# A change to a kernel

A Trainium2 kernel in Tile for eight cores. Each change is traced through the code before it is run; then its result is given, and at the end why.

## The inputs

From the reference program:

~~~python
D_MODEL = 1024
BATCH = 1
SEQ = 256
DEPTH = 2
GRID_W = 64
CTX_LEN = 256
N_BRANCH = 4
BRANCH_WIDTH = 256
POOL_WIDTH = 256
POOL_GROUPS = 4
POOL_GROUP_DIM = POOL_WIDTH // POOL_GROUPS
POOL_WINDOWS = (2, 4, 8, 16)
NA_HEADS = 4
NA_HEAD_DIM = 64
NA_WIDTH = NA_HEADS * NA_HEAD_DIM
NA_ROWS = 8
NA_COLS = 16
DIFF_HEADS = 4
DIFF_HEAD_DIM = 32
DIFF_QK_WIDTH = DIFF_HEADS * 2 * DIFF_HEAD_DIM
DIFF_V_WIDTH = DIFF_HEADS * 2 * DIFF_HEAD_DIM
MLA_HEADS = 4
MLA_NOPE_DIM = 64
MLA_ROPE_DIM = 32
MLA_V_DIM = 64
MLA_Q_RANK = 256
MLA_KV_RANK = 128
FFN_HIDDEN = 2816
N_ADA = 9
ROPE_BASE = 10000.0
Q_BLOCK = 128
NORM_EPS = 1e-6
NEG_INF = -1e30
MIX_SPLITS = (POOL_WIDTH, NA_WIDTH, NA_WIDTH, NA_WIDTH, DIFF_QK_WIDTH, DIFF_QK_WIDTH, DIFF_V_WIDTH, MLA_Q_RANK, MLA_KV_RANK, MLA_ROPE_DIM, N_BRANCH * D_MODEL)
MIX_IN_WIDTH = sum(MIX_SPLITS)
kernel_name = 'hybrid_pool_na_diff_mla_dit_block'
~~~

The reference program's inputs, by name, type and shape, before any split over the cores:

~~~text
x: bfloat16 [1, 256, 1024]
c: bfloat16 [1, 1024]
ctx: bfloat16 [1, 256, 1024]
c_ctx: bfloat16 [1024]
ada_w: bfloat16 [2, 1024, 9216]
ada_b: bfloat16 [2, 9216]
norm_g: bfloat16 [2, 3, 1024]
ffn_w_in: bfloat16 [2, 2, 1024, 5632]
ffn_w_out: bfloat16 [2, 2, 2816, 1024]
mix_w_in: bfloat16 [2, 1024, 6304]
pool_w: bfloat16 [2, 4, 64, 64]
pool_scale: bfloat16 [2, 256]
na_rpb: bfloat16 [2, 4, 15, 31]
diff_lambda: bfloat16 [2, 4, 32]
diff_subln_g: bfloat16 [2, 64]
mla_q_norm_g: bfloat16 [2, 256]
mla_kv_norm_g: bfloat16 [2, 128]
mla_w_qb: bfloat16 [2, 256, 384]
mla_w_kvb: bfloat16 [2, 128, 512]
branch_w_out: bfloat16 [2, 4, 256, 1024]
mix_w_out: bfloat16 [2, 1024, 1024]
final_norm_g: bfloat16 [1024]
~~~

## The kernel

This version passes the check below. Parts that the changes do not touch are left out, as marked.

~~~python
import math
import numpy as np
import ml_dtypes
import concourse.bass as bass
from concourse import mybir
BF = mybir.dt.bfloat16
F16 = mybir.dt.float16
F32 = mybir.dt.float32
I32 = mybir.dt.int32
ACT = mybir.ActivationFunctionType
ALU = mybir.AluOpType
AX = mybir.AxisListType
G8 = [list(range(8))]
ALL = ("core_a", "core_b", "hbm")
HEAD = ("core_b", "hbm")
LAT, CTX, HA, HB = 0, 1, 2, 3
# ... lines 17 to 31 left out
def _constants():
# ... lines 33 to 52 left out
    rope = np.stack([cos, sin], 1)
# ... lines 54 to 68 left out
def kernel(tc, ins, outs):
# ... lines 70 to 77 left out
    pid = nc.partition_id()
    half = pid // 4
    from contextlib import ExitStack
    with ExitStack() as st:
        wp = st.enter_context(tc.sbuf_pool(name="wp", bufs=1))
        ap_ = st.enter_context(tc.sbuf_pool(name="actp", bufs=1))
        pp = st.enter_context(tc.psum_pool(name="pp", bufs=8))
        dp = st.enter_context(tc.tile_pool(name="dp", bufs=1, space=bass.MemoryType.DRAM))
        def ps(shape, dt=F32):
            return pp.tile(shape, dt, tag="ps", name="ps")
# ... lines 88 to 90 left out
        def wload(dst, src, depth=2):
            i = nc.sync.dma_start(out=dst, in_=src)
            if len(chain) >= depth:
                tc.add_manual_dep(i.ins, chain[-depth].ins.name, SYNC, reason="few bulk loads in flight")
            chain.append(i)
            if pacing[0]:
                paced.append(i)
        def pump(k):
            for _ in range(min(k, len(paced))):
                tc.add_manual_dep(paced.pop(0).ins, pe_last[0].ins.name, SYNC, reason="load between exchanges")
        pe_last = [None]
# ... lines 102 to 116 left out
        def ada_src(l, lo, n):
            return ins["ada_w"][l, :, :].rearrange("(k p) n -> p k n", p=128)[:, :, bass.ds(pid * n + lo, n)]
        nc.scalar.dma_start(out=xin[:, 0, :], in_=ins["x"][0, :, :])
        adawA = wp.tile([128, 8, 256], BF, name="adawA")
        wload(adawA[:], ada_src(0, 0, 256))
        nc.scalar.dma_start(out=xin[:, 1, :], in_=ins["ctx"][0, :, :])
        nc.sync.dma_start(out=vecB[0:48, :], in_=ins["norm_g"][:, :, :].rearrange("l s (k p) -> (l s k) p", p=128))
        def load_ffn(l, f, between=None):
            wi = wp.tile([128, 8, 2, 352], BF, name=f"wi{l}{f}", tag="wi", bufs=2)
            src = ins["ffn_w_in"][l, f, :, :].rearrange("(k p) n -> p k n", p=128)
            for ab in range(2):
                for k2 in range(2):
                    wload(wi[:, 4 * k2:4 * k2 + 4, ab, :], src[:, 4 * k2:4 * k2 + 4, bass.ds(pid * 352 + ab * 2816, 352)])
            if between:
                between()
            wo = wp.tile([128, 3, 1024], BF, name=f"wo{l}{f}", tag="wo", bufs=2)
            so = ins["ffn_w_out"][l, f, :, :]
            wload(wo[:, 0:2, :], so[0:256, :].rearrange("(k p) n -> p k n", p=128))
            wload(wo[0:96, 2, :], so[256:352, :])
            return wi, wo
# ... lines 137 to 148 stand in the diff
                wload(kqv[:, :, i, 64:128], w[:, :, bass.ds(hd * 64 + o2, 64)], 3)
            qb = wp.tile([128, 2, 96], BF, name=f"wqb{l}", tag="wqb")
# ... lines 151 to 157 stand in the diff
            pw = wp.tile([64, 64], BF, name=f"wpw{l}", tag="wpw")
            wload(pw[:], ins["pool_w"][l, 0, :, :])
            gt = wp.tile([128, 8, 4, 128], BF, name=f"wg{l}", tag="wg")
            for i in range(4):
                wload(gt[:, :, i, :], w[:, :, bass.ds(pid * 128 + 2208 + 1024 * i, 128)])
            bw = wp.tile([64, 4, 4, 128], BF, name=f"wbw{l}", tag="wbw")
            wload(bw[:].rearrange("d i h n -> d (i h) n"),
                  ins["branch_w_out"][l, :, :, :].rearrange("i (h d) n -> d (i h) n", d=64))
            mo = wp.tile([128, 1024], BF, name=f"wmo{l}", tag="wmo")
            wload(mo[:], ins["mix_w_out"][l, :, :])
            d.update(pw=pw, gt=gt, bw=bw, mo=mo)
        W = {}
        adawB = wp.tile([128, 8, 896], BF, name="adawB", tag="adaw")
        def load_adaB():
            for k in range(0, 8, 2):
                wload(adawB[:, k:k + 2, :], ada_src(0, 2048, 896)[:, k:k + 2, :])
        W["f00"] = load_ffn(0, 0, load_adaB)
# ... lines 175 to 187 left out
        rope = wp.tile([128, 2, 256], F16, name="rope")
        ropeq = wp.tile([128, 2, 128], F16, name="ropeq")
# ... lines 190 to 219 left out
        ones = wp.tile([128, 128], BF, name="ones")
        nc.vector.memset(ones[:], 1.0 / 1024)
        epst = wp.tile([128, 32], BF, name="epst")
# ... lines 223 to 225 left out
        on128 = wp.tile([128, 1], BF, name="on128")
        nc.gpsimd.memset(on128[:], 1.0 / 128)
        on256 = wp.tile([128, 1], BF, name="on256")
# ... lines 229 to 248 left out
        gq = wp.tile([128, 4], F32, name="gq")
        gkv = wp.tile([128, 2], F32, name="gkv")
# ... lines 251 to 282 left out
        def rsqrt(shape, x, key):
            y = ap_.tile(shape, F32, tag=key + "y", name="rsy")
            t = ap_.tile(shape, F32, tag=key + "t", name="rst")
            r = ap_.tile(shape, F32, tag=key + "r", name="rsr")
            def fill():
                if pend:
                    pend.pop(0)()
            nc.vector.tensor_scalar(out=y[:].bitcast(I32), in0=x.bitcast(I32), scalar1=-0.5, scalar2=MAGIC,
                                    op0=ALU.mult, op1=ALU.add)
            fill()
            nc.vector.tensor_tensor(out=t[:], in0=y[:], in1=x, op=ALU.mult)
            fill()
            nc.vector.tensor_tensor(out=t[:], in0=t[:], in1=y[:], op=ALU.mult)
            fill()
            nc.vector.scalar_tensor_tensor(out=t[:], in0=t[:], scalar=RB, in1=t[:], op0=ALU.add, op1=ALU.mult)
            fill()
            nc.vector.scalar_tensor_tensor(out=r[:], in0=t[:], scalar=RA, in1=y[:], op0=ALU.add, op1=ALU.mult)
            return r
# ... lines 301 to 307 left out
        def ada_mm(w, n, key):
# ... lines 309 to 315 left out
            with tc.collective(replica_groups=G8, shared_outs=[every[:]], sems=1, stream="ada") as cc:
                inc = cc.remote_dma_broadcast_einops(every[:], mine[:], remote_sem=cc.sems[0], repeat="R p j s -> S p R j s")
                cc.wait_inc(cc.sems[0], inc, acquire=[every[:]])
# ... lines 319 to 343 left out
        sn = ["lat", "ctx", "lat", "ctx"]
        TK = [32, 32, 16, 16]
        MD = [0, 1, 0, 0]
        def buf(t, name, n, dt, bufs=1):
# ... lines 348 to 350 left out
        def send_part(t, part):
            rv = buf(t, "rv", 64, F16).rearrange("p (r n) -> p r n", r=8)
            with tc.collective(replica_groups=G8, shared_outs=[rv], sems=1, stream=sn[t]) as cc:
                inc = cc.remote_dma_broadcast_einops(rv, part.rearrange("p s k f -> p s (k f)"),
                                                     remote_sem=cc.sems[0], rearrange="R p S f -> S p R f")
                cc.wait_inc(cc.sems[0], inc, acquire=[rv])
# ... lines 357 to 366 left out
        def step_R(t, rv, l, s, loads=0):
            p = ps([128, 8, TK[t]])
            for r in range(8):
                pe_last[0] = nc.tensor.matmul(p[:].rearrange("p k f -> p (k f)"), lhsT=ident, rhs=rv[:, r, :], start=r == 0, stop=r == 7)
            pump(loads)
            hn = buf(t, "h", 8, F32, 2).rearrange("p (k f) -> p k f", k=8)
            nc.vector.tensor_tensor(out=hn, in0=h[t], in1=p[:], op=ALU.add)
            h[t] = hn
            square(t)
            scaled(t, vB[:, 48:56] if l == 2 else mods[l, 3 * s + 1][:, :, MD[t]])
# ... lines 377 to 393 left out
        def step_T(t, l, s):
            return gather_u(t, normed(t, mods[l, 3 * s][:, :, MD[t]]))
        def gather_u(t, xn):
            u = buf(t, "u", 64, F16).rearrange("p (r k f) -> p r k f", r=8, k=8)
            with tc.collective(replica_groups=G8, shared_outs=[u], sems=1, stream=sn[t]) as cc:
                inc = cc.remote_dma_broadcast_einops(u, xn, remote_sem=cc.sems[0], repeat="R p k f -> S p R k f")
                cc.wait_inc(cc.sems[0], inc, acquire=[u])
            return u
        def evac_part(part, ct, p, gate, t):
            g = gate[:, ct, MD[t]:MD[t] + 1]
            dst = part[:, :, ct, :]
            src = p.rearrange("p (s f) -> p s f", s=8)
            if ct & 2:
                nc.scalar.activation(out=dst, in_=src, func=ACT.Copy, scale=g)
            else:
                nc.vector.tensor_scalar(out=dst, in0=src, scalar1=g, scalar2=None, op0=ALU.mult)
        def warmup(n):
            p = ps([128, 512])
            for _ in range(n):
                nc.tensor.matmul(p[:], lhsT=ident, rhs=warmsrc[:], start=True, stop=True)
        def ffn(t, l, f, u):
# ... lines 415 to 436 left out
            gate = mods[l, 6 * f + 2]
            part = buf(t, "part", 64, F16).rearrange("p (s k f) -> p s k f", s=8, k=8)
            for hf in range(2):
                if hf == 0:
                    pa = [ps([128, 2, n]) for _ in range(2)]
                    dst = [pa[0][:, 0, :], pa[0][:, 1, :], pa[1][:, 0, :], pa[1][:, 1, :]]
                    order = [(m, c) for m in range(3) for c in range(4)]
                    first = (0, 2)
                else:
                    pa = [ps([128, 2, n]), ps([128, n]), ps([128, n])]
                    dst = [pa[0][:, 0, :], pa[0][:, 1, :], pa[1][:], pa[2][:]]
                    order = [(m, c) for c in range(4) for m in range(3)]
                    first = (0, 2, 3)
                for m, c in order:
                    mm = 128 if m < 2 else 96
                    ct = hf * 4 + c
                    nc.tensor.matmul(dst[c], lhsT=wo[0:mm, m, ct * 128:(ct + 1) * 128], rhs=hid[0:mm, m, :],
                                     start=m == 0 and c in first, stop=m == 2, skip_group_check=True)
                for c in (0, 2, 1, 3):
                    evac_part(part, hf * 4 + c, dst[c], gate, t)
                if hf == 1:
                    rvs[t] = send_part(t, part)
                yield
# ... lines 460 to 518 stand in the diff
            ta = ap_.tile([128, n], F32, tag=key + "ta", name="ta")
            tb = ap_.tile([128, n], F32, tag=key + "tb", name="tb")
            nc.vector.tensor_tensor(out=ta[64:128], in0=x[64:128], in1=table[64:128, 0, :], op=ALU.mult)
            nc.vector.tensor_tensor(out=tb[64:128], in0=p2[64:128], in1=table[64:128, 1, :], op=ALU.mult)
            nc.vector.tensor_tensor(out=x[64:128], in0=ta[64:128], in1=tb[64:128], op=ALU.add)
        nc_last = [None]
        dve_last = [None]
        def gates(t, l, u, M):
            w = W[f"m{l}"]
            tg = M["tg"] = ap_.tile([128, 4, 256], F32, tag=f"tg{t}", name="tg")
            for i2 in range(2):
                p = ps([128, 2, 256])
                for i in range(2):
                    for k in range(8):
                        nc_last[0] = nc.tensor.matmul(p[:, i, :], lhsT=w["gt"][:, k, i2 * 2 + i, :], rhs=u[:, :, k, :], start=k == 0, stop=k == 7)
                    if i == 0:
# ... lines 535 to 590 stand in the diff
            p2 = ps([96, n])
            nc.tensor.matmul(p2[64:96], lhsT=perm[64:96, 64:96], rhs=x[64:96], start=True, stop=True)
            ta = ap_.tile([128, n], F32, tag=key + "ta", name="ta")
            tb = ap_.tile([128, n], F32, tag=key + "tb", name="tb")
            nc.vector.tensor_tensor(out=ta[64:96], in0=x[64:96], in1=table[64:96, 0, :], op=ALU.mult)
            nc.vector.tensor_tensor(out=tb[64:96], in0=p2[64:96], in1=table[64:96, 1, :], op=ALU.mult)
            nc.vector.tensor_tensor(out=y[64:96], in0=ta[64:96], in1=tb[64:96], op=ALU.add)
        class Softmax:
            def __init__(self, parts, nk, row=None):
                self.nk, self.row = nk, row
                self.p = ps([128, 512])
                for lo, mms in parts:
                    for i, (a, b) in enumerate(mms):
                        nc.tensor.matmul(self.p[:, lo:lo + 256], lhsT=a, rhs=b, start=i == 0, stop=i == len(mms) - 1)
                nm = ap_.tile([128, 1], F32, tag="nm", name="nm", bufs=4)
                nc.vector.reduce_max(out=nm[:], in_=self.p[:, 0:nk], axis=AX.X, negate=True)
                if row is not None:
                    nr = ap_.tile([128, 1], F32, tag="nmr", name="nmr", bufs=4)
                    nc.vector.tensor_tensor(out=nr[:], in0=nm[:], in1=row, op=ALU.mult)
                    nm = nr
                self.P = ap_.tile([128, 512], F16, tag="P", name="P", bufs=4)
                self.sm = ap_.tile([128, 1], F32, tag="sm", name="sm", bufs=4)
                nc.scalar.activation(out=self.P[:, 0:nk], in_=self.p[:, 0:nk], func=ACT.Exp, bias=nm[:],
                                     scale=1.0 if row is None else row, accum_out=self.sm[:])
            def fin(self, factor=None):
                r = ap_.tile([128, 1], F32, tag="rs", name="rs", bufs=4)
                nc.vector.reciprocal(out=r[:], in_=self.sm[:])
                self.d = ap_.tile([128, 128], F16, tag="diag", name="diag", bufs=4)
                if factor is None:
                    nc.vector.tensor_scalar(out=self.d[:], in0=ident16[:], scalar1=r[:], scalar2=None, op0=ALU.mult)
                else:
                    nc.vector.tensor_scalar(out=self.d[:], in0=ident16[:], scalar1=r[:], scalar2=factor, op0=ALU.mult, op1=ALU.mult)
        def pt(Ps, nk, ev):
            n = nk // 128
            p = ps([128, 4, 128])
            for kt in range(n):
                for i, (P, d) in enumerate(Ps):
                    pe_last[0] = nc.tensor.matmul(p[:, kt, :], lhsT=P[:, kt * 128:(kt + 1) * 128], rhs=d[:], start=i == 0, stop=i == len(Ps) - 1)
            PT = ap_.tile([128, 4, 128], F16, tag="PT", name="PT", bufs=3)
            if ev:
                nc.scalar.activation(out=PT[:, 0:n, :], in_=p[:, 0:n, :], func=ACT.Copy)
            else:
                nc.vector.tensor_copy(out=PT[:, 0:n, :], in_=p[:, 0:n, :])
            return PT
        class Attention:
            def __init__(self, t, l, Ms):
# ... lines 637 to 643 stand in the diff
                for i in range(2):
                    nc.tensor.transpose(pu[:, i, :], self.M["upT"][:, i * 128:(i + 1) * 128], ident16[0:64, 0:64])
                self.up = ap_.tile([128, 2, 64], F16, tag="up", name="up")
                nc.vector.tensor_copy(out=self.up[:], in_=pu[:])
            def pool2(self):
                pb = ps([64, 128])
                for i in range(2):
                    nc.tensor.matmul(pb[:], lhsT=self.up[:, i, :], rhs=band[:, i, :], start=i == 0, stop=i == 1)
                self.pl = ap_.tile([64, 128], F16, tag="pl", name="pl")
                nc.vector.tensor_copy(out=self.pl[:], in_=pb[:])
            def pool3(self):
                py = ps([64, 128])
                nc.tensor.matmul(py[:], lhsT=self.w["pw"][:], rhs=self.pl[:], start=True, stop=True)
                nc.vector.tensor_scalar(out=self.y[:, 0, :], in0=py[:], scalar1=vC[0:64, 6 + self.l:7 + self.l], scalar2=None, op0=ALU.mult)
            def scores(self, q, kname, lo, hi, with_bias=False):
                parts = []
                for i, s in enumerate(self.srcs):
                    mms = []
                    if with_bias and s == LAT:
                        mms.append((flip, bias[self.l][:].rearrange("p i j -> p (i j)")))
                    mms.append((q[lo:hi, :], self.Ms[s][kname][lo:hi, :]))
                    parts.append((i * 256, mms))
                return parts
            def vt(self, name, c0, c1):
                return [self.Ms[s][name][:, i, c0:c1] for s in self.srcs for i in range(2)]
            def S(self, job):
                M = self.M
                if job == "na":
                    self.P[job] = Softmax(self.scores(M["qT"], "kT", 0, 64, True), self.nk)
                elif job == "d0":
                    self.P[job] = Softmax(self.scores(M["qT"], "kT", 64, 96), self.nk)
# ... lines 675 to 681 stand in the diff
                self.PT = pt([(self.P[j].P, self.P[j].d) for j in jobs], self.nk, ev)
            def outT(self, vs):
                p = ps([64, 128])
                for kt in range(len(vs)):
                    nc.tensor.matmul(p[:], lhsT=vs[kt], rhs=self.PT[:, kt, :], start=kt == 0, stop=kt == len(vs) - 1)
                return p
            def O(self, job):
                if job == "na":
                    po = self.outT(self.vt("V", 0, 64))
# ... lines 691 to 697 stand in the diff
                    for kt in range(len(vs)):
                        nc.tensor.matmul(po[:], lhsT=self.PT[:, kt, :], rhs=vs[kt], start=kt == 0, stop=kt == len(vs) - 1)
                    junk = ap_.tile([128, 64], F32, tag="junk", name="junk")
                    ss = ap_.tile([128, 1], F32, tag="ss", name="ss")
                    nc.scalar.activation(out=junk[:], in_=po[:], func=ACT.Square, accum_out=ss[:])
                    x = ap_.tile([128, 1], F32, tag="ssx", name="ssx")
                    nc.vector.tensor_scalar(out=x[:], in0=ss[:], scalar1=1.0 / 64, scalar2=1e-6, op0=ALU.mult, op1=ALU.add)
                    r = rsqrt([128, 1], x[:], "rdf")
                    self.on = ap_.tile([128, 64], F16, tag=f"on{self.t}", name="on")
                    nc.vector.tensor_scalar(out=self.on[:], in0=po[:], scalar1=r[:], scalar2=RC, op0=ALU.mult, op1=ALU.mult)
            def post(self):
                pd = ps([64, 128], F16)
                nc.tensor.transpose(pd[:], self.on[:], ident16[:])
# ... lines 711 to 756 stand in the diff
            x = t - HA
            xn = normed(t, None)
            po = [ps([16, 512], F16) for _ in range(2)]
            for k in range(8):
                nc.tensor.transpose(po[k // 4][:, k % 4 * 128:k % 4 * 128 + 128], xn[:, k, :], ident16[:])
            ot = wp.tile([16, 1024], BF, name=f"ot{x}")
            nc.vector.tensor_copy(out=ot[:, 0:512], in_=po[0][:])
            nc.scalar.activation(out=ot[:, 512:1024], in_=po[1][:], func=ACT.Copy)
            fin = wp.tile([128, 1024], BF, name=f"fin{x}")
            with tc.collective(replica_groups=G8, shared_outs=[fin[:]], sems=1, stream=sn[t]) as cc:
                inc = cc.remote_dma_broadcast_einops(fin[:], ot[:], remote_sem=cc.sems[0], repeat="R q f -> S (R q) f")
                cc.wait_inc(cc.sems[0], inc, acquire=[fin[:]])
            nc.sync.dma_start(out=out[0, :, :].rearrange("(r x q) f -> x r q f", x=2, q=16)[x], in_=fin[:])
        u = [None, None]
        enter(LAT)
        square(LAT)
        rL = stats(LAT)
        aev = ada_mm(adawA, 2, "0a")
        pvB = ps([128, 48], BF)
        nc.tensor.transpose(pvB[:], vecB[0:48, :], ident[0:48, 0:48])
        nc.vector.tensor_copy(out=vB[:, 0:48], in_=pvB[:])
        warmup(7)
# ... lines 779 to 791 left out
        def run(g, n=99):
            for _ in range(n):
                if next(g, "end") == "end":
                    return
        for l in range(2):
            last = l == 1
            g = ffn(LAT, l, 0, u[LAT])
            if l == 1:
                run(g, 3)
                step_R(CTX, rvs[CTX], 1, 0, 3)
                run(g, 1)
                u[CTX] = step_T(CTX, 1, 0)
# ... lines 804 to 808 left out
            g = ffn(CTX, l, 0, u[CTX])
            run(g, 3)
            step_R(LAT, rvs[LAT], l, 1, 3)
            run(g, 1)
            u[LAT] = step_T(LAT, l, 1)
            run(g, 2)
            if l == 0:
                small_late()
            run(g)
# ... lines 818 to 872 stand in the diff
            if not last:
# ... lines 874 to 881 stand in the diff
            al.T(["mla"], True)
            if not last:
                ac.S("na")
                ac.pool1()
# ... lines 886 to 919 stand in the diff
            ac.T(["d0", "d1"], False)
            pump(5)
            ac.pool2()
            ac.F("na")
            run(gc, 1)
            ac.O("d")
            ac.T(["na"], True)
            ac.pool3()
            ac.F("mla")
            warmup(2)
            ac.O("na")
            ac.T(["mla"], True)
# ... lines 932 to 939 stand in the diff
            run(zl)
            zc = merge(CTX, l, Ms[1])
            run(zc, 4)
            warmup(3)
            run(zc)
            step_R(LAT, rvs[LAT], l, 2, 3)
            warmup(4)
            u[LAT] = step_T(LAT, l, 2)
            aev = ada_mm(adaw1, 9, "1")
            step_R(CTX, rvs[CTX], l, 2, 3)
            warmup(3)
            g = ffn(LAT, l, 1, u[LAT])
            run(g, 1)
            u[CTX] = step_T(CTX, l, 2)
            run(g)
            ada_fin(1, aev, 9, 0, vB[:, 56:128])
            g = ffn(CTX, l, 1, u[CTX])
            run(g, 3)
            step_R(LAT, rvs[LAT], 1, 0, 3)
            run(g, 1)
            u[LAT] = step_T(LAT, 1, 0)
            run(g)
~~~

## The check

Each version is built for the chip and then run in the instruction-level simulator with its race detector on. The run must end, and the outputs must be finite and agree with the reference within bounds. A version can fail by a data race, a semaphore race, a deadlock, NaN or inf, wrong values, a read of memory that it has not written, or a refusal by the build. The simulator fills memory that was never written with NaN and refuses most reads of bytes that still belong to an earlier tile. Tile gives a tile its slot at its first write; tiles of one tag take their slots in the order in which the code first writes them, while other ready work may be reordered; a deadlock over slots is found when the kernel is built. The race detector takes semaphore waits and drains, with what follows from them, as order. Queue order serves between TensorE's matmuls and transposes, except in the row-tile case below; on another engine it does not order a compute instruction's write after an earlier compute instruction's read, whatever the distance. It also counts as data races, when nothing orders them, two engines on one PSUM bank and 32-partition quadrant, reads included; two matmuls from different row tiles of one tiling mode into one bank and quadrant; and two Pool instructions in which different Q7 cores both read or both write the same 16 partitions, the cores being counted from each operand's start partition. A wait on an engine's compute instruction covers its earlier compute instructions. Most reads of SBUF or PSUM bytes last written under another tensor's name are refused, padding included.

## Change 1, to the kernel above

~~~diff
--- before.py
+++ after.py
@@ -137,12 +137,13 @@
         def load_mix(l, between=None):
             w = ins["mix_w_in"][l, :, :].rearrange("(k p) n -> p k n", p=128)
             hd = pid % 4
-            A = wp.tile([128, 8, 116], BF, name=f"wA{l}", tag="wA")
+            A = wp.tile([128, 8, 128], BF, name=f"wA{l}", tag="wA")
             wload(A[:, :, 0:64], w[:, :, bass.ds(hd * 64, 64)], 4)
-            wload(A[:, :, 64:80], w[:, :, bass.ds(pid * 16 + 1792, 16)], 4)
-            wload(A[:, :, 80:96], w[:, :, bass.ds(pid * 16 + 1920, 16)], 4)
-            wload(A[:, :, 96:112], w[:, :, bass.ds(pid * 16 + 2048, 16)], 4)
-            wload(A[:, :, 112:116], w[:, :, bass.ds(pid * 4 + 2176, 4)], 4)
+            wload(A[:, :, 64:96], w[:, :, 2176:2208], 4)
+            wload(A[:, :, 96:112], w[:, :, bass.ds(pid * 16 + 1792, 16)], 4)
+            wload(A[:, :, 112:128], w[:, :, bass.ds(pid * 16 + 1920, 16)], 4)
+            kvw = wp.tile([128, 8, 128], BF, name=f"wkvw{l}", tag="wkvw")
+            wload(kvw[:], w[:, :, 2048:2176], 4)
             kqv = wp.tile([128, 8, 3, 128], BF, name=f"wkqv{l}", tag="wkqv")
             for i, (o1, o2) in enumerate(((512, 1280), (256, 1024), (768, 1536))):
                 wload(kqv[:, :, i, 0:64], w[:, :, bass.ds(hd * 64 + o1, 64)], 3)
@@ -151,7 +152,7 @@
             wload(qb[:], ins["mla_w_qb"][l, :, :].rearrange("(a p) n -> p a n", a=2), 3)
             kvb = wp.tile([128, 128], BF, name=f"wkvb{l}", tag="wkvb")
             wload(kvb[:], ins["mla_w_kvb"][l, :, :], 3)
-            d = dict(A=A, kqv=kqv, qb=qb, kvb=kvb)
+            d = dict(A=A, kvw=kvw, kqv=kqv, qb=qb, kvb=kvb)
             W[f"m{l}"] = d
             if between:
                 between()
@@ -460,59 +461,69 @@
         rvs = [None] * 4
         def mix_proj(t, l, u, kv_only, M):
             w = W[f"m{l}"]
-            pA = ps([116, 256])
-            for k in range(8):
-                nc.tensor.matmul(pA[:], lhsT=w["A"][:, k, :], rhs=u[:, :, k, :], start=k == 0, stop=k == 7)
-            lt = ap_.tile([52, 256], F16, tag=f"lt{t}", name="lt")
-            nc.scalar.activation(out=lt[:], in_=pA[64:116], func=ACT.Copy)
-            mq = ap_.tile([128, 2, 256], F16, tag=f"mq{t}", name="mq")
-            mkv = ap_.tile([128, 256], F16, tag=f"mkv{t}", name="mkv")
-            kr = ap_.tile([96, 256], F16, tag=f"kr{t}", name="kr")
-            with tc.collective(replica_groups=G8, shared_outs=[mq[:], mkv[:], kr[64:96, :]], sems=1, stream=sn[t]) as cc:
-                inc = 0
+            class P:
+                pass
+            def A():
+                n = 96 if kv_only else 128
+                pA = ps([128, 256])
+                for k in range(8):
+                    nc.tensor.matmul(pA[0:n], lhsT=w["A"][:, k, 0:n], rhs=u[:, :, k, :], start=k == 0, stop=k == 7)
+                if t == LAT:
+                    M["kr"] = ap_.tile([96, 256], F16, tag=f"kr{t}", name="kr")
+                else:
+                    M["km"] = ap_.tile([96, 256], F16, tag=f"km{t}", name="km")
                 if not kv_only:
-                    inc += cc.remote_dma_broadcast_einops(mq[:], lt[0:32, :], remote_sem=cc.sems[0],
-                                                          repeat="R (a p) f -> S (R p) a f", sizes=dict(a=2))
-                inc += cc.remote_dma_broadcast_einops(mkv[:], lt[32:48, :], remote_sem=cc.sems[0], repeat="R p f -> S (R p) f")
-                inc += cc.remote_dma_broadcast_einops(kr[64:96, :], lt[48:52, :], remote_sem=cc.sems[0], repeat="R p f -> S (R p) f")
-                cc.wait_inc(cc.sems[0], inc, acquire=([] if kv_only else [mq[:]]) + [mkv[:], kr[64:96, :]])
-            M["mq"], M["mkv"], M["kr"] = mq, mkv, kr
-            if not kv_only:
-                uh = ap_.tile([128, 8, 128], F16, tag="uh", name="uh")
-                nc.vector.tensor_copy(out=uh[:].rearrange("p k (r f) -> p r k f", f=32), in_=u[:, bass.ds(half * 4, 4), :, :])
-            ua = ap_.tile([128, 8, 256], F16, tag="ua", name="ua")
-            nc.vector.tensor_copy(out=ua[:].rearrange("p k (r f) -> p r k f", f=32), in_=u)
-            if not kv_only:
-                upT = ap_.tile([64, 256], F16, tag=f"upT{t}", name="upT")
-                nc.vector.tensor_copy(out=upT[:], in_=pA[0:64])
-                M["upT"] = upT
-            yield
-            kT = M["kT"] = ap_.tile([128, 256], F16, tag=f"kT{t}", name="kT")
-            pk = ps([128, 256])
-            for k in range(8):
-                pe_last[0] = nc.tensor.matmul(pk[:], lhsT=w["kqv"][:, k, 0, :], rhs=u[:, :, k, :], start=k == 0, stop=k == 7)
-            nc.scalar.activation(out=kT[:], in_=pk[:], func=ACT.Copy)
-            yield
-            if not kv_only:
+                    lt = ap_.tile([32, 256], F16, tag=f"lt{t}", name="lt")
+                    nc.scalar.activation(out=lt[:], in_=pA[96:128], func=ACT.Copy)
+                nc.scalar.activation(out=(M["kr"] if t == LAT else M["km"])[64:96, :], in_=pA[64:96], func=ACT.Copy)
+                if not kv_only:
+                    mq = M["mq"] = ap_.tile([128, 2, 256], F16, tag=f"mq{t}", name="mq")
+                    with tc.collective(replica_groups=G8, shared_outs=[mq[:]], sems=1, stream=sn[t]) as cc:
+                        inc = cc.remote_dma_broadcast_einops(mq[:], lt[:], remote_sem=cc.sems[0],
+                                                             repeat="R (a p) f -> S (R p) a f", sizes=dict(a=2))
+                        cc.wait_inc(cc.sems[0], inc, acquire=[mq[:]])
+                    upT = M["upT"] = ap_.tile([64, 256], F16, tag=f"upT{t}", name="upT")
+                    nc.vector.tensor_copy(out=upT[:], in_=pA[0:64])
+            def copies():
+                if not kv_only:
+                    uh = M["uh"] = ap_.tile([128, 8, 128], F16, tag="uh", name="uh")
+                    nc.vector.tensor_copy(out=uh[:].rearrange("p k (r f) -> p r k f", f=32), in_=u[:, bass.ds(half * 4, 4), :, :])
+                ua = M["ua"] = ap_.tile([128, 8, 256], F16, tag="ua", name="ua")
+                nc.vector.tensor_copy(out=ua[:].rearrange("p k (r f) -> p r k f", f=32), in_=u)
+            def KV():
+                p = ps([128, 256])
+                for k in range(8):
+                    nc.tensor.matmul(p[:], lhsT=w["kvw"][:, k, :], rhs=u[:, :, k, :], start=k == 0, stop=k == 7)
+                kvg = M["kvg"] = ap_.tile([128, 256], F16, tag=f"kvg{t}", name="kvg")
+                sq = M["kvsq"] = ap_.tile([128, 256], BF, tag=f"mkvsq{t}", name="mkvsq")
+                nc.scalar.activation(out=sq[:], in_=p[:], func=ACT.Square)
+                nc.vector.tensor_scalar(out=kvg[:], in0=p[:], scalar1=gkv[:, l:l + 1], scalar2=None, op0=ALU.mult)
+            def K():
+                kT = M["kT"] = ap_.tile([128, 256], F16, tag=f"kT{t}", name="kT")
+                pk = ps([128, 256])
+                for k in range(8):
+                    pe_last[0] = nc.tensor.matmul(pk[:], lhsT=w["kqv"][:, k, 0, :], rhs=u[:, :, k, :], start=k == 0, stop=k == 7)
+                nc.scalar.activation(out=kT[:], in_=pk[:], func=ACT.Copy)
+            def Q():
                 qT = M["qT"] = ap_.tile([128, 128], F16, tag=f"qT{t}", name="qT")
                 pq = ps([128, 128])
                 for k in range(8):
-                    nc.tensor.matmul(pq[:], lhsT=w["kqv"][:, k, 1, :], rhs=uh[:, k, :], start=k == 0, stop=k == 7)
+                    nc.tensor.matmul(pq[:], lhsT=w["kqv"][:, k, 1, :], rhs=M["uh"][:, k, :], start=k == 0, stop=k == 7)
                 nc.scalar.activation(out=qT[:], in_=pq[:], func=ACT.Copy, scale=qscale[:])
-            yield
-            if t == LAT:
-                rotate(kT, rope, 256, "k")
-            yield
-            V = M["V"] = ap_.tile([128, 2, 128], F16, tag=f"V{t}", name="V")
-            pV = ps([128, 2, 128])
-            for i in range(2):
-                for k in range(8):
-                    nc.tensor.matmul(pV[:, i, :], lhsT=ua[:, k, i * 128:(i + 1) * 128], rhs=w["kqv"][:, k, 2, :], start=k == 0, stop=k == 7)
-            nc.scalar.activation(out=V[:], in_=pV[:], func=ACT.Copy)
-            yield
-            if t == LAT:
-                rotate(qT, ropeq, 128, "q")
-            yield
+            def V():
+                V = M["V"] = ap_.tile([128, 2, 128], F16, tag=f"V{t}", name="V")
+                pV = ps([128, 2, 128])
+                for i in range(2):
+                    for k in range(8):
+                        nc.tensor.matmul(pV[:, i, :], lhsT=M["ua"][:, k, i * 128:(i + 1) * 128], rhs=w["kqv"][:, k, 2, :], start=k == 0, stop=k == 7)
+                nc.scalar.activation(out=V[:], in_=pV[:], func=ACT.Copy)
+            def rot_k():
+                rotate(M["kT"], rope, 256, "k")
+            def rot_q():
+                rotate(M["qT"], ropeq, 128, "q")
+            o = P()
+            o.A, o.copies, o.KV, o.K, o.Q, o.V, o.rot_k, o.rot_q = A, copies, KV, K, Q, V, rot_k, rot_q
+            return o
         def rotate(x, table, n, key):
             p2 = ps([128, n])
             nc.tensor.matmul(p2[64:128], lhsT=perm[64:128, 64:128], rhs=x[64:128], start=True, stop=True)
@@ -535,56 +546,51 @@
                         yield
                 nc.scalar.activation(out=tg[:, 2 * i2:2 * i2 + 2, :], in_=p[:], func=ACT.Tanh, scale=0.5)
                 yield
-        def mla(t, l, kv_only, M):
+        def mla_kv(t, l, M):
             w = W[f"m{l}"]
-            mq, mkv, kr = M["mq"], M["mkv"], M["kr"]
-            kvg = ap_.tile([128, 256], F16, tag="kvg", name="kvg")
-            sq = ap_.tile([128, 256], BF, tag="mkvsq", name="mkvsq")
-            nc.scalar.activation(out=sq[:], in_=mkv[:], func=ACT.Square)
-            if not kv_only:
-                mqd = mq[:, :, bass.ds(half * 128, 128)]
-                sq2 = ap_.tile([128, 2, 128], BF, tag="mqsq", name="mqsq")
-                nc.vector.tensor_tensor(out=sq2[:], in0=mqd, in1=mqd, op=ALU.mult)
-            nc.vector.tensor_scalar(out=kvg[:], in0=mkv[:], scalar1=gkv[:, l:l + 1], scalar2=None, op0=ALU.mult)
-            yield
-            n = 2 if kv_only else 3
-            p = ps([128, 3])
-            nc.tensor.matmul(p[:, 0:n], lhsT=ones[:], rhs=epst[:, 0:n], start=True, stop=False, skip_group_check=True)
+            p = ps([128, 2])
+            nc.tensor.matmul(p[:], lhsT=ones[:], rhs=epst[:, 0:2], start=True, stop=False, skip_group_check=True)
             for i in range(2):
-                nc.tensor.matmul(p[:, i:i + 1], lhsT=sq[:, i * 128:(i + 1) * 128], rhs=on128[:], start=False, stop=True, skip_group_check=True)
-            if not kv_only:
-                for a in range(2):
-                    nc.tensor.matmul(p[:, 2:3], lhsT=sq2[:, a, :], rhs=on256[:], start=False, stop=a == 1, skip_group_check=True)
+                nc.tensor.matmul(p[:, i:i + 1], lhsT=M["kvsq"][:, i * 128:(i + 1) * 128], rhs=on128[:], start=False, stop=True, skip_group_check=True)
             pkv = ps([128, 2, 128])
             for i in range(2):
-                nc.tensor.matmul(pkv[:, i, :], lhsT=kvg[:, i * 128:(i + 1) * 128], rhs=w["kvb"][:], start=True, stop=True)
-            r = M["rq"] = rsqrt([128, n], p[:, 0:n], f"rm{t}{n}")
+                nc.tensor.matmul(pkv[:, i, :], lhsT=M["kvg"][:, i * 128:(i + 1) * 128], rhs=w["kvb"][:], start=True, stop=True)
+            r = rsqrt([128, 2], p[:], f"rm{t}")
             kvt = M["kvt"] = ap_.tile([128, 2, 128], F16, tag=f"kvt{t}", name="kvt")
             for i in range(2):
                 nc.scalar.activation(out=kvt[:, i, :], in_=pkv[:, i, :], func=ACT.Copy, scale=r[:, i:i + 1])
-            if not kv_only:
-                xq = ap_.tile([128, 2, 128], F16, tag="xq", name="xq")
-                for a in range(2):
-                    nc.vector.tensor_scalar(out=xq[:, a, :], in0=mq[:, a, bass.ds(half * 128, 128)],
-                                            scalar1=gq[:, 2 * l + a:2 * l + a + 1], scalar2=None, op0=ALU.mult)
             yield
-            if not kv_only:
-                qm = M["qm"] = ap_.tile([96, 128], F16, tag=f"qm{t}", name="qm")
-                pq = ps([96, 128])
-                for a in range(2):
-                    nc.tensor.matmul(pq[:], lhsT=w["qb"][:, a, :], rhs=xq[:, a, :], start=a == 0, stop=a == 1)
-                nc.scalar.activation(out=qm[:], in_=pq[:], func=ACT.Copy)
-            km = M["km"] = ap_.tile([96, 256], F16, tag=f"km{t}", name="km")
-            if t == CTX:
-                nc.vector.tensor_copy(out=km[64:96], in_=kr[64:96])
-            else:
-                rotate32(kr, km, rope, 256, "k")
-            yield
+            if t == LAT:
+                km = M["km"] = ap_.tile([96, 256], F16, tag=f"km{t}", name="km")
+                rotate32(M["kr"], km, rope, 256, "k")
             pk = ps([64, 256], F16)
             for i in range(2):
                 nc.tensor.transpose(pk[:, i * 128:(i + 1) * 128], kvt[:, i, 0:64], ident16[:])
-            nc.scalar.activation(out=km[0:64], in_=pk[:], func=ACT.Copy)
-            if not kv_only and t == LAT:
+            nc.scalar.activation(out=M["km"][0:64], in_=pk[:], func=ACT.Copy)
+            yield
+        def mla_q(t, l, M):
+            w = W[f"m{l}"]
+            mq = M["mq"]
+            mqd = mq[:, :, bass.ds(half * 128, 128)]
+            sq2 = ap_.tile([128, 2, 128], BF, tag="mqsq", name="mqsq")
+            nc.scalar.activation(out=sq2[:], in_=mqd, func=ACT.Square)
+            xq = ap_.tile([128, 2, 128], F16, tag="xq", name="xq")
+            for a in range(2):
+                nc.vector.tensor_scalar(out=xq[:, a, :], in0=mq[:, a, bass.ds(half * 128, 128)],
+                                        scalar1=gq[:, 2 * l + a:2 * l + a + 1], scalar2=None, op0=ALU.mult)
+            yield
+            p = ps([128, 1])
+            nc.tensor.matmul(p[:], lhsT=ones[:], rhs=epst[:, 0:1], start=True, stop=False, skip_group_check=True)
+            for a in range(2):
+                nc.tensor.matmul(p[:], lhsT=sq2[:, a, :], rhs=on256[:], start=False, stop=a == 1, skip_group_check=True)
+            qm = M["qm"] = ap_.tile([96, 128], F16, tag=f"qm{t}", name="qm")
+            pq = ps([96, 128])
+            for a in range(2):
+                nc.tensor.matmul(pq[:], lhsT=w["qb"][:, a, :], rhs=xq[:, a, :], start=a == 0, stop=a == 1)
+            nc.scalar.activation(out=qm[:], in_=pq[:], func=ACT.Copy)
+            M["rq"] = rsqrt([128, 1], p[:], f"rq{t}")
+            yield
+            if t == LAT:
                 rotate32(qm, qm, ropeq, 128, "q")
             yield
         def rotate32(x, y, table, n, key):
@@ -637,7 +643,8 @@
                 self.t, self.l, self.Ms, self.M, self.w = t, l, Ms, Ms[t], W[f"m{l}"]
                 self.srcs = [LAT, CTX] if t == LAT else [CTX]
                 self.nk = 256 * len(self.srcs)
-                self.y = ap_.tile([64, 4, 128], F16, tag=f"y{t}", name="y")
+                self.y = ap_.tile([64, 3, 128], F16, tag=f"y{t}", name="y")
+                self.ym = ap_.tile([64, 128], F16, tag=f"ym{t}", name="ym")
                 self.P = {}
             def pool1(self):
                 pu = ps([128, 2, 64], F16)
@@ -675,7 +682,7 @@
                 elif job == "d1":
                     self.P[job] = Softmax(self.scores(M["qT"], "kT", 96, 128), self.nk)
                 else:
-                    self.P[job] = Softmax(self.scores(M["qm"], "km", 0, 96), self.nk, M["rq"][:, 2:3])
+                    self.P[job] = Softmax(self.scores(M["qm"], "km", 0, 96), self.nk, M["rq"][:])
             def F(self, job):
                 self.P[job].fin(neglam[:, self.l:self.l + 1] if job == "d1" else None)
             def T(self, jobs, ev):
@@ -691,7 +698,7 @@
                     nc.vector.tensor_copy(out=self.y[:, 1, :], in_=po[:])
                 elif job == "mla":
                     po = self.outT(self.vt("kvt", 64, 128))
-                    nc.vector.tensor_copy(out=self.y[:, 3, :], in_=po[:])
+                    nc.vector.tensor_copy(out=self.ym[:], in_=po[:])
                 else:
                     vs = self.vt("V", 64, 128)
                     po = ps([128, 64])
@@ -711,46 +718,70 @@
                 nc.vector.tensor_scalar(out=self.y[:, 2, :], in0=pd[:], scalar1=subg[:, self.l:self.l + 1], scalar2=None, op0=ALU.mult)
             def send(self):
                 t = self.t
-                ys = ap_.tile([64, 8, 4, 128], F16, tag=f"ys{t}", name="ys", bufs=1)
+                ys = ap_.tile([64, 8, 3, 128], F16, tag=f"ys{t}", name="ys", bufs=1)
                 with tc.collective(replica_groups=G8, shared_outs=[ys[:]], sems=1, stream=sn[t]) as cc:
                     inc = cc.remote_dma_broadcast_einops(ys[:], self.y[:], remote_sem=cc.sems[0], repeat="R d b q -> S d R b q")
                     cc.wait_inc(cc.sems[0], inc, acquire=[ys[:]])
                 self.M["ys"] = ys
+            def send_mla(self):
+                t = self.t
+                ys = ap_.tile([64, 8, 128], F16, tag=f"ysm{t}", name="ysm", bufs=1)
+                with tc.collective(replica_groups=G8, shared_outs=[ys[:]], sems=1, stream=sn[t]) as cc:
+                    inc = cc.remote_dma_broadcast_einops(ys[:], self.ym[:], remote_sem=cc.sems[0], repeat="R d q -> S d R q")
+                    cc.wait_inc(cc.sems[0], inc, acquire=[ys[:]])
+                self.M["ysm"] = ys
         def merge(t, l, M):
             w = W[f"m{l}"]
             f0 = 16 if t == HB else 0
             fs = slice(f0, f0 + TK[t])
             n = 8 * TK[t]
             ys = M["ys"][:].rearrange("d g b (r f) -> d g b r f", f=32)
+            ysm = M["ysm"][:].rearrange("d g (r f) -> d g r f", f=32)
             tg = M["tg"][:].rearrange("p b (r f) -> p b r f", f=32)
             gate = mods[l, 5]
+            early = t >= HA
             acc = None
+            def proj(x, start, stop):
+                for ct in order:
+                    nc.tensor.matmul(dst[ct], lhsT=w["mo"][:, ct * 128:(ct + 1) * 128], rhs=x,
+                                     start=start and ct in first, stop=stop, skip_group_check=True)
             for i in range(4):
                 p = ps([128, 8, TK[t]])
                 for hh in range(4):
-                    nc.tensor.matmul(p[:].rearrange("p r f -> p (r f)"), lhsT=w["bw"][:, i, hh, :],
-                                     rhs=ys[:, hh:hh + 5:4, i, :, fs], start=hh == 0, stop=hh == 3)
-                z = ap_.tile([128, 256], F32, tag="z", name="z", bufs=3)[:, 0:n]
+                    rhs = ys[:, hh:hh + 5:4, i, :, fs] if i < 3 else ysm[:, hh:hh + 5:4, :, fs]
+                    nc.tensor.matmul(p[:].rearrange("p r f -> p (r f)"), lhsT=w["bw"][:, i, hh, :], rhs=rhs, start=hh == 0, stop=hh == 3)
+                last_z = early and i == 3
+                z = ap_.tile([128, 256], F16 if last_z else F32, tag="z16" if last_z else "z", name="z", bufs=2 if last_z else 3)[:, 0:n]
                 nc.vector.scalar_tensor_tensor(out=z.rearrange("p (r f) -> p r f", r=8), in0=tg[:, i, :, fs], scalar=1.0, in1=p[:],
                                                op0=ALU.add, op1=ALU.mult)
                 if acc is None:
                     acc = z
-                else:
-                    if i == 3:
+                elif not last_z:
+                    if i == (2 if early else 3):
                         nz = ap_.tile([128, 256], F16, tag="mrg", name="mrg")[:, 0:n]
                     else:
                         nz = ap_.tile([128, 256], F32, tag="zacc", name="zacc", bufs=2)[:, 0:n]
                     nc.vector.tensor_tensor(out=nz, in0=acc, in1=z, op=ALU.add)
                     acc = nz
+                if early and i == 2:
+                    pq = [ps([128, 2, n]) for _ in range(4)]
+                    dst = [pq[ct // 2][:, ct % 2, :] for ct in range(8)]
+                    order, first = (0, 2, 1, 3, 4, 6, 5, 7), (0, 2, 4, 6)
+                    proj(acc, True, False)
                 yield
             part = buf(t, "part", 64, F16).rearrange("p (s k f) -> p s k f", s=8, k=8)
-            for c4 in range(2):
-                pq = [ps([128, 2, n]) for _ in range(2)]
-                for c in range(4):
-                    ct = c4 * 4 + c
-                    nc.tensor.matmul(pq[c // 2][:, c % 2, :], lhsT=w["mo"][:, ct * 128:(ct + 1) * 128], rhs=acc, start=True, stop=True)
-                for c in (0, 2, 1, 3):
-                    evac_part(part, c4 * 4 + c, pq[c // 2][:, c % 2, :], gate, t)
+            if early:
+                proj(z, False, True)
+                for ct in order:
+                    evac_part(part, ct, dst[ct], gate, t)
+            else:
+                for c4 in range(2):
+                    pq = [ps([128, 2, n]) for _ in range(2)]
+                    for c in range(4):
+                        ct = c4 * 4 + c
+                        nc.tensor.matmul(pq[c // 2][:, c % 2, :], lhsT=w["mo"][:, ct * 128:(ct + 1) * 128], rhs=acc, start=True, stop=True)
+                    for c in (0, 2, 1, 3):
+                        evac_part(part, c4 * 4 + c, pq[c // 2][:, c % 2, :], gate, t)
             rvs[t] = send_part(t, part)
             yield
         def final(t):
@@ -818,55 +849,57 @@
             Ms = [{}, {}]
             pl = mix_proj(LAT, l, u[LAT], False, Ms[0])
             gl = gates(LAT, l, u[LAT], Ms[0])
-            run(pl, 5)
+            pl.A()
+            pl.copies()
+            pl.K()
+            pl.Q()
+            pl.rot_k()
             step_R(CTX, rvs[CTX], l, 1)
+            pl.KV()
+            u[CTX] = step_T(CTX, l, 1)
+            pl.V()
             run(gl, 1)
-            u[CTX] = step_T(CTX, l, 1)
-            run(pl)
+            pl.rot_q()
+            kl, ql = mla_kv(LAT, l, Ms[0]), mla_q(LAT, l, Ms[0])
+            al = Attention(LAT, l, Ms)
+            run(kl, 1)
             run(gl, 1)
-            ml = mla(LAT, l, False, Ms[0])
-            al = Attention(LAT, l, Ms)
-            run(ml, 1)
+            run(ql, 1)
             al.pool1()
-            warmup(2)
-            run(ml, 1)
-            run(gl, 1)
+            run(kl, 1)
+            run(ql, 1)
             al.pool2()
             if not last:
                 small_later()
             run(gl, 1)
+            run(ql)
+            al.pool3()
             pc = mix_proj(CTX, l, u[CTX], last, Ms[1])
-            run(pc, 1)
-            run(ml, 1)
-            al.pool3()
-            run(pc, 1)
+            pc.KV()
+            pc.K()
             pump(8 if l == 0 else 6)
-            run(ml)
-            mc = mla(CTX, l, last, Ms[1])
+            kc = mla_kv(CTX, l, Ms[1])
+            run(kc, 1)
+            al.S("d0")
+            pc.A()
+            al.S("d1")
+            pc.copies()
+            al.S("na")
+            run(kc, 1)
+            al.F("d0")
+            al.F("d1")
+            pc.V()
+            al.S("mla")
+            al.T(["d0", "d1"], False)
+            pump(4)
             if not last:
+                run(gl)
                 gc = gates(CTX, l, u[CTX], Ms[1])
                 ac = Attention(CTX, l, Ms)
-            al.S("d0")
-            run(pc, 1)
-            run(mc, 1)
-            al.S("d1")
-            warmup(2)
-            run(pc, 1)
-            run(mc, 1)
-            al.S("na")
-            warmup(2)
-            run(mc, 1)
-            al.F("d0")
-            al.F("d1")
-            run(pc)
-            run(mc)
-            al.T(["d0", "d1"], False)
-            pump(4)
-            al.S("mla")
-            if not last:
-                run(gc, 1)
+                qc = mla_q(CTX, l, Ms[1])
+                pc.Q()
             else:
-                warmup(3)
+                run(gl)
             al.F("na")
             al.O("d")
             al.T(["na"], True)
@@ -874,8 +907,6 @@
                 ac.S("d0")
                 run(gc, 1)
                 ac.S("d1")
-            else:
-                warmup(3)
             al.F("mla")
             al.O("na")
             warmup(2)
@@ -886,34 +917,37 @@
             else:
                 warmup(2)
             al.post()
+            al.send()
             if not last:
                 ac.F("d0")
                 ac.F("d1")
             al.O("mla")
-            al.send()
+            al.send_mla()
+            if not last:
+                run(qc)
             if last:
-                warmup(6)
+                warmup(3)
                 gA, gB = (merge(t, l, Ms[0]) for t in (HA, HB))
                 for t in (HA, HB):
                     h[t] = h[LAT][:, :, 16 * (t - HA):16 * (t - HA) + 16]
                 run(gA)
+                run(gB, 4)
+                step_R(HA, rvs[HA], l, 2)
                 run(gB)
-                step_R(HA, rvs[HA], l, 2)
-                warmup(4)
                 uA = step_T(HA, l, 2)
                 step_R(HB, rvs[HB], l, 2)
-                warmup(4)
+                warmup(2)
                 uB = step_T(HB, l, 2)
-                warmup(4)
+                warmup(2)
                 run(ffn(HA, l, 1, uA))
                 g = ffn(HB, l, 1, uB)
                 run(g, 5)
                 step_R(HA, rvs[HA], 2, 0)
                 run(g)
                 final(HA)
-                warmup(7)
+                warmup(1)
                 step_R(HB, rvs[HB], 2, 0)
-                warmup(4)
+                warmup(2)
                 final(HB)
                 break
             ac.S("mla")
@@ -932,8 +966,9 @@
             pump(3)
             run(gc, 1)
             ac.post()
+            ac.send()
             ac.O("mla")
-            ac.send()
+            ac.send_mla()
             zl = merge(LAT, l, Ms[0])
             run(zl, 4)
             warmup(3)
~~~

### Trace

1. The hunks in order.
- `load_mix`: tile `A` goes from 116 to 128 columns. New tile `kvw` [128,8,128], tag `wkvw`. Five loads before, five after.
- `d`: gains `kvw`.
- `mix_proj`: the generator becomes an object with A, copies, KV, K, Q, V, rot_k, rot_q. `mkv` and its broadcast go. `kr`/`km` rows 64:96 come straight from PSUM. Tags `kvg{t}`, `mkvsq{t}`.
- `mla` splits into `mla_kv` (2 yields) and `mla_q` (3 yields). `rq` becomes [128,1].
- `Attention`: `y` [64,3,128] plus `ym` [64,128]. Row scale `M["rq"][:]`. New `send_mla`.
- `merge`: reads `ysm`. For HA and HB it projects in two passes with four banks and an F16 `z16`.
- Main loop: calls re-ordered; runs of `gl`, `gc`, `kl`, `ql`, `kc`, `qc` re-counted; warmups removed.

2. Weight columns. From MIX_SPLITS the MLA query starts at 256+768+768 = 1792, kv at 2048, rope at 2176, gates at 2208. `A[:, :, 64:96]` takes 2176:2208, 96:112 takes 1792+16·pid, 112:128 takes 1920+16·pid, and `kvw` takes 2048:2176. All match, and the load count is unchanged, so the pairing in `paced` is too.

3. `A()`. With n = 128, `pA[96:128]` goes to `lt` partitions 0–31: rows 0–15 are a=0, 16–31 are a=1, as `"R (a p) f -> S (R p) a f"` needs. ACT reads quadrants 2 and 3 and DVE reads 0 and 1; the operands start at 0, 64 and 96. With kv_only, n = 96 and only 64:96 is read. `kr` rows 0:64 are never written; does anything read them? `rotate32` reads only `x[64:96]`. Closed.

4. `KV()`. ACT Square and DVE `tensor_scalar` both read one bank. The Trainium skill's PSUM page counts two readers on one bank and quadrant as a collision; Tile serializes same-bank pairs of two engines within a tensor, so this closes. Channel order is natural, as `(R p)` was.

5. CTX `km`: who writes rows 64:96 before `al.S("mla")`? `pc.KV()`, `run(kc, 1)` (to kvt), `pc.A()` (creates `M["km"]`, writes 64:96), second `run(kc, 1)` (writes 0:64), then `al.S("mla")`. For LAT, two `run(kl, 1)` write both halves, and `ql` runs 1, 1, rest, so the rotation of `qm` precedes the score. `ua` exists before `pc.V()`, `uh` before `pc.Q()`. Closed.

6. `mla_q` uses `epst[:, 0:1]` where column 2 served before. The fill of `epst` is left out; nothing printed shows columns that differ. `sq2` on ACT uses `half`, a register value. Neither carries a finding.

7. Softmax slots. Tag `P` has bufs=4: al d0, d1, na, mla fill all four. The fifth, `ac.S("d0")`, needs d0's slot, freed by `al.T(["d0", "d1"], False)`, which is earlier in the code. The sixth takes d1's. `sm` of d0 and d1 is read in `al.F("d0")`, `al.F("d1")`, earlier too. No cycle.

8. `merge` early. n = 128, `pq` is four banks of [128,2,128] fp32, 1 KiB each. Order 0,2,1,3: ct=0 starts and clears its bank's bits, ct=1 then overwrites on clear bits, and `proj(z, False, True)` accumulates. The PSUM page of the Trainium skill gives exactly this rule (first_mm on the first matmul of the bank only, disjoint columns). gB holds four banks over `step_R(HA)`, leaving four of eight; the later pass needs no new bank. `run(gB, 4)` ends after i=3, and `run(gB)` emits the projection. Closed.

9. `ysm[:, hh:hh+5:4, :, fs]` is 2×4×TK = n columns, and `ysm` is filled by `send_mla` before either merge. `y[:,0..2]` are written by pool3, O("na") and post before `send()`. `send` and `send_mla` are independent collectives on one stream; the handling of semaphores by a stream is not printed, so no fault is claimed.

10. Gate generators. In `gates`, each i2 yields after `if i == 0:` and again after the Tanh that writes `tg[:, 2 * i2:2 * i2 + 2, :]`. That is four yields, and the second Tanh is emitted only on the fourth `next`. For `gl`: three `run(gl, 1)` and then `run(gl)` in both branches, so it completes.

11. For `gc` (l = 0), the old calls were: the removed `run(gc, 1)` after `al.S("mla")`, one between `ac.S("d0")` and `ac.S("d1")`, one after `ac.F("na")`, one after `pump(3)`. Four. The new branch reads `run(gl)`, `gc = gates(...)`, `ac = ...`, `qc = ...`, `pc.Q()` and has no run of `gc`. Three remain.
- First: i2=0, i=0 matmuls.
- Second: i=1 matmuls, Tanh into `tg[:, 0:2, :]`.
- Third: i2=1, i=0 matmuls, then yield.
The fourth never comes. Could it be in an omitted line? The stretch from `al.F("na")` to `run(zc)` is fully covered by printed lines and hunks: old 870–873, 874–881, 882–885, 886–919, 920–931, 932–939, 940–944. None holds a further `run(gc`.

12. Consequence. `zc = merge(CTX, l, Ms[1])` reads `tg[:, i, :, fs]` for i = 0..3 as `in0` of `scalar_tensor_tensor`. For i = 2 and i = 3 those bytes (columns 512:1024 of the tile's 1024 fp32) have no writer. At l = 0 this is the first CTX `tg`, under its own tag `tg1`, so no earlier layer left values there under this name. The read is certain on every schedule, in `run(zc, 4)`.

13. Weighing. Projection, splits, slots and banks close. The certain fault is the dropped `run(gc, 1)`: half of the context gate tile is read unwritten at layer 0, before the context residual is sent. Since memory never written holds NaN, the same fault could instead be reported as NaN; the direct description is an unwritten read. The forecast is failure by such a read in the CTX merge.

Verdict before the run: it reads memory that it has not written, or goes out of bounds (chance of passing: 4 in 100).

### Result

The version read memory that it had not written, or went out of bounds.

~~~text
concourse.bass_interp.WorkerFailure: Worker process crashed during simulation: 1 (exit code 1), 2 (exit code 1), 3 (exit code 1), 4 (exit code 1), 5 (exit code 1), 6 (exit code 1), 7 (exit code 1), 8 (exit code 1)
Worker 1 raised RuntimeError: Attempt to read data for sbuf tensor tg_1212 (id: 207) accessed memory that's uninitialized
(The other workers' errors are in this exception's `raised`, and on stderr.)
~~~

## Trying a fix

Steps 11 and 12 found this fault: `tg_1212` is likely layer 0's context gate tile, whose second Tanh is never emitted. A repair must supply the fourth `next` before `zc`; draining `gc` after `pump(3)` does so without moving its first three parts.

~~~diff
--- before.py
+++ after.py
@@ -965,5 +965,5 @@
             ac.T(["mla"], True)
             pump(3)
-            run(gc, 1)
+            run(gc)
             ac.post()
             ac.send()
~~~

The last call now emits the i=1 matmuls of the second pair and the Tanh into columns 2 and 3, before `merge(CTX, ...)` reads them. It opens no further PSUM tile and `u[CTX]` is still live there. The remaining risk is a second fault hidden in the layer 1 half merges or in left-out lines; the traced counts of the other generators are complete, so passing is likely. Chance of passing: 88 in 100.

The patched version passed the check.

The run confirms that the fourth step closes the read and that no second fault shows in the simulator; the patched version was not run on a chip. The patch cures the fault, since the missing gates are now computed, and it adds no order. It gives up the interleaving of the last two gate steps: both are now emitted after `pump(3)`, with no call between them. Putting `run(gc, 1)` back beside `pc.Q()`, after `gc` is created, would also bring the count to four.

## Why change 1 failed

The rule that decides is the check's: most reads of memory that the version has not written are refused, and so is this one of `tg` as `in0` of `scalar_tensor_tensor`. The number of yields comes from the code of `gates`. Before the change, the deleted `run(gc, 1)` after `al.S("mla")` was the first of four calls, so that the call after `pump(3)` reached the fourth step, which holds the second Tanh, before the read in `merge`.

A chip would be harmed (not run): by the code, two of the four branch gates of the context stream would come from whatever bytes SBUF held.

The trace in hindsight. The forecast was right. Step 11 decided it, and its count holds against the printed lines, as do the columns that step 12 names. Step 6 rests on left-out lines for `epst`, and step 9 on unprinted stream handling; the patched version keeps both, so the check raises nothing there, though the chip is not settled by that. Step 13 allowed for NaN as the report; the message settles it as an uninitialized read. The trace named no second fault, and the run showed none.

To carry over. When a change re-interleaves generators that are advanced by counted `run(g, 1)` calls, count the yields against the remaining calls, and check which write sits behind the last yield reached before a consumer reads the tile.
